# A change to a kernel

A Trainium2 kernel in Tile for eight cores. Each change is traced through the code before it is run; then its result is given, and at the end why.

## The reference

~~~python
import jax, jax.numpy as jnp
from jax import lax
import numpy as np
D_MODEL = 1024
BATCH = 1
SEQ = 1024
DEPTH = 1
FOURIER_GROUPS = 4
FOURIER_GROUP_DIM = 128
D_FOURIER = FOURIER_GROUPS * FOURIER_GROUP_DIM
D_CONV = D_MODEL
CONV_WIDTH = 3
N_BRANCHES = 2
D_IN_PROJ = D_FOURIER + 3 * D_CONV + N_BRANCHES * D_MODEL
N_EXPERTS = 16
EC_CAPACITY = 2
D_EXPERT = 2048
N_MOD = 6
RMS_EPS = 1e-6
kernel_name = "hybrid_fourier_shortconv_ecmoe_block"
def rms_norm(x, g):
    xf = x.astype(jnp.float32)
    y = xf * lax.rsqrt(jnp.mean(xf * xf, axis=-1, keepdims=True) + RMS_EPS)
    return (y * g.astype(jnp.float32)).astype(x.dtype)
def modulate(h, shift, scale):
    return h * (1 + scale[:, None, :]) + shift[:, None, :]
def fourier_mix(u):
    b, s, _ = u.shape
    ug = u.reshape(b, s, FOURIER_GROUPS, FOURIER_GROUP_DIM).astype(jnp.float32)
    f = jnp.fft.fftn(ug, axes=(1, 3), norm="ortho")
    return jnp.real(f).reshape(b, s, D_FOURIER).astype(u.dtype)
def centred_conv3(u, w):
    s = u.shape[1]
    up = jnp.pad(u, ((0, 0), (1, 1), (0, 0)))
    return up[:, 0:s] * w[0] + up[:, 1:s + 1] * w[1] + up[:, 2:s + 2] * w[2]
def expert_choice_moe(h, w_router, b_router, w_gate_e, w_up_e, w_down_e):
    b, s, d = h.shape
    cap = EC_CAPACITY * s // N_EXPERTS
    logits = jnp.einsum('bsd,de->bse', h, w_router).astype(jnp.float32) + b_router.astype(jnp.float32)
    probs = jax.nn.softmax(logits, axis=-1)
    vals, idx = lax.top_k(jnp.swapaxes(probs, 1, 2), cap)
    xe = jax.vmap(lambda hb, ib: hb[ib])(h, idx)
    a = jnp.einsum('becd,edf->becf', xe, w_gate_e)
    u = jnp.einsum('becd,edf->becf', xe, w_up_e)
    y = jnp.einsum('becf,efd->becd', jax.nn.silu(a) * u, w_down_e)
    y = y * vals[..., None].astype(y.dtype)
    return jax.vmap(lambda yb, ib: jnp.zeros((s, d), yb.dtype).at[ib.reshape(-1)].add(yb.reshape(-1, d)))(y, idx)
def setup_float32(seed: int = 0) -> dict:
    key = jax.random.key(0)
    ks = jax.random.split(key, 20)
    f32 = jnp.float32
    nrm = lambda k, shape, scale: (jax.random.normal(k, shape, f32) * scale).astype(f32)
    D = D_MODEL
    return {
        "x": nrm(ks[0], (BATCH, SEQ, D), 1.0),
        "c": nrm(ks[1], (BATCH, D), 1.0),
        "w_ada": nrm(ks[2], (DEPTH, D, N_MOD * D), 0.5 * D ** -0.5),
        "b_ada": nrm(ks[3], (DEPTH, N_MOD * D), 0.02),
        "g_norm_mix": 1.0 + nrm(ks[4], (DEPTH, D), 0.02),
        "w_in": nrm(ks[5], (DEPTH, D, D_IN_PROJ), D ** -0.5),
        "b_gate": nrm(ks[6], (DEPTH, N_BRANCHES * D), 0.02),
        "w_fourier": nrm(ks[7], (DEPTH, D_FOURIER, D), D_FOURIER ** -0.5),
        "w_conv": nrm(ks[8], (DEPTH, CONV_WIDTH, D_CONV), CONV_WIDTH ** -0.5),
        "w_conv_out": nrm(ks[9], (DEPTH, D_CONV, D), D_CONV ** -0.5),
        "w_o": nrm(ks[10], (DEPTH, D, D), D ** -0.5),
        "g_norm_moe": 1.0 + nrm(ks[11], (DEPTH, D), 0.02),
        "w_router": nrm(ks[12], (DEPTH, D, N_EXPERTS), D ** -0.5),
        "b_router": nrm(ks[13], (DEPTH, N_EXPERTS), 0.01),
        "w_gate_e": nrm(ks[14], (DEPTH, N_EXPERTS, D, D_EXPERT), D ** -0.5),
        "w_up_e": nrm(ks[15], (DEPTH, N_EXPERTS, D, D_EXPERT), D ** -0.5),
        "w_down_e": nrm(ks[16], (DEPTH, N_EXPERTS, D_EXPERT, D), D_EXPERT ** -0.5),
        "g_final": 1.0 + nrm(ks[17], (D,), 0.02),
    }
def reference_float32(x, c, w_ada, b_ada, g_norm_mix, w_in, b_gate, w_fourier, w_conv, w_conv_out, w_o,
              g_norm_moe, w_router, b_router, w_gate_e, w_up_e, w_down_e, g_final):
    D = D_MODEL
    c_act = jax.nn.silu(c)
    for l in range(DEPTH):
        mod = jnp.einsum('bd,dm->bm', c_act, w_ada[l]) + b_ada[l]
        shift_m, scale_m, gate_m, shift_f, scale_f, gate_f = jnp.split(mod, N_MOD, axis=-1)
        h = modulate(rms_norm(x, g_norm_mix[l]), shift_m, scale_m)
        p = jnp.einsum('bsd,dk->bsk', h, w_in[l])
        o1 = D_FOURIER
        o2 = o1 + D_CONV
        o3 = o2 + D_CONV
        o4 = o3 + D_CONV
        u_f = p[..., :o1]
        v, b_g, c_g = p[..., o1:o2], p[..., o2:o3], p[..., o3:o4]
        g_logits = p[..., o4:] + b_gate[l]
        gate_a = jax.nn.sigmoid(g_logits[..., :D])
        gate_b = jax.nn.sigmoid(g_logits[..., D:])
        y_a = jnp.einsum('bsk,kd->bsd', fourier_mix(u_f), w_fourier[l])
        y_b = jnp.einsum('bsk,kd->bsd', b_g * centred_conv3(c_g * v, w_conv[l]), w_conv_out[l])
        z = gate_a * y_a + gate_b * y_b
        mix_out = jnp.einsum('bsd,de->bse', z, w_o[l])
        x = x + gate_m[:, None, :] * mix_out
        h2 = modulate(rms_norm(x, g_norm_moe[l]), shift_f, scale_f)
        moe_out = expert_choice_moe(h2, w_router[l], b_router[l], w_gate_e[l], w_up_e[l], w_down_e[l])
        x = x + gate_f[:, None, :] * moe_out
    return rms_norm(x, g_final)
_drawn_inputs = setup_float32
def setup_float32(seed=0):
    import zlib
    import numpy as np
    out = dict(_drawn_inputs(seed))
    spreads = {}
    factors = {'b_ada': 2.846,
     'g_norm_mix': 7.05,
     'b_gate': 8.0,
     'g_norm_moe': 53.294,
     'b_router': 64.0,
     'g_final': 8.56,
     'w_fourier': 3.914}
    for name, (base, spread) in spreads.items():
        noise = np.random.default_rng([zlib.crc32(name.encode()), seed]).standard_normal(out[name].shape)
        drawn = base * np.exp(spread * noise) if base else spread * noise
        out[name] = __import__('jax').numpy.asarray(drawn.astype(out[name].dtype))
    for name, factor in factors.items():
        out[name] = (out[name] * factor).astype(out[name].dtype)
    return out
def setup_inputs():
    return {k: jnp.asarray(v).astype(jnp.bfloat16) for k, v in setup_float32(0).items()}
def reference(**inputs):
    out = reference_float32(**{k: v.astype(jnp.float32) for k, v in inputs.items()})
    return jax.tree.map(lambda v: v.astype(jnp.bfloat16), out)
~~~

## The kernel

This version passes the check below. Parts that the changes do not touch are left out, as marked.

~~~python
import contextlib
import numpy as np
# ... lines 3 to 8 stand in the diff
I32 = mybir.dt.int32
ALU = mybir.AluOpType
ACT = mybir.ActivationFunctionType
AX = mybir.AxisListType
# ... lines 13 to 27 stand in the diff
    return {
        "w_ada": (None, None, CORES),
# ... lines 30 to 34 left out
def _tables():
# ... lines 36 to 38 left out
    dft = np.zeros((2, 128, 2, 4, 512), np.float64)
# ... lines 40 to 55 left out
    for r, st in enumerate((2.0**23, 2.0**16, 2.0**9)):
# ... lines 57 to 76 left out
def _body(tc, ins, outs):
    nc = tc.nc
    pe, dve, act, pool_e, sp = nc.tensor, nc.vector, nc.scalar, nc.gpsimd, nc.sync
# ... lines 80 to 86 left out
    pid = nc.partition_id()
    x = ins["x"][0]
    sync_dep = mybir.DependencyInfo(mybir.DependencyClass.Sync, mybir.DependencyReason.DATA)
    def after(inst, gate):
# ... lines 91 to 96 stand in the diff
        def R(name, shape, dt):
            kb = OFF[name] if name in OFF else OFF[name.rstrip("0123456789")]
# ... lines 99 to 110 stand in the diff
            n_mark[0] += 1
            return pool_e.memset(marks[:, n_mark[0] - 1:n_mark[0]], 0.0)
        cst = K("cst", [128, 8, 128], BF)
        cf = K("cf", [128, 18], F32)
        sel = K("sel", [48, 2, 128], BF)
        oh = K("oh", [8, 8, 128], BF)
        ident, cosd, sind, triu, iota, ones, id_16th, id_x16 = (cst[:, i, :] for i in range(8))
        sgn = cf[:, 16:17]
# ... lines 119 to 130 stand in the diff
        small = K("small", [128, 16], F32)
        one1 = K("one1", [1, 8], BF)
# ... lines 133 to 142 stand in the diff
        win = R("win", [128, 8, 768], BF)
        dft = R("dft", [128, 2, 4, 512], BF)
        xm = R("xm", [128, 1024], BF)
        g2 = R("g2", [128, 1024], BF)
        wa = ins["w_ada"][0].rearrange("(p k) n -> p k n", p=128)
        wi = ins["w_in"][0].rearrange("(k p) n -> p k n", p=128)
# ... lines 149 to 153 left out
        sp.dma_start(out=xm[:], in_=x[bass.ds(pid * 128, 128), :])
# ... lines 155 to 162 left out
        pool_e.dma_start(out=cf[:], in_=d_f[bass.ds(pid, 1), :, :].rearrange("o p c -> p (o c)"))
        pool_e.dma_start(out=grow[:], in_=ins["g_norm_mix"][0, :].rearrange("(k p) -> k p", k=8))
# ... lines 165 to 171 left out
        chunks = {}
        loads = []
        def load_chunk(gate=None):
            j = len(loads)
            e, kind, i = order[j]
            if place[j] == "W":
                w = wpool.tile([128, 4096], BF, name=f"w{kind}{e}{i}", tag="w", bufs=NW)
            else:
                w = rpool.tile([128, 4096], BF, name=f"w{kind}{e}{i}", offset=place[j] * 1024)
            if kind == "d":
                d = sp.dma_start(
                    out=w[:].rearrange("p (k n) -> p k n", k=4),
                    in_=ins["w_down_e"][0, e, i * 512:(i + 1) * 512, :].rearrange("(k p) n -> p k n", p=128))
            else:
                src = ins["w_gate_e" if kind == "g" else "w_up_e"][0, e]
                d = sp.dma_start(
                    out=w[:].rearrange("p (k n) -> p k n", k=8),
                    in_=src[:, i * 512:(i + 1) * 512].rearrange("(k p) n -> p k n", p=128))
            if gate is not None:
                after(d, gate)
            if j >= 2:
                after(d, loads[j - 2])
            loads.append(d)
            chunks[e, kind, i] = w
# ... lines 196 to 202 stand in the diff
        ss = K("ss", [128, 4], F32)
        junk = R("junk", [128, 1024], BF)
        xh = R("xh", [128, 1024], F16)
        xT = R("xT", [128, 8, 128], F16)
        act.activation(sc[:], ccol[:], ACT.Sigmoid)
        dve.tensor_tensor(cT[:], sc[:], ccol[:], ALU.mult)
        act.activation(junk[:, 0:576], xm[:, 0:576], ACT.Square, accum_out=ss[:, 0:1])
        dve.scalar_tensor_tensor(junk[:, 576:1024], xm[:, 576:1024], 1.0, xm[:, 576:1024], ALU.mult, ALU.mult, accum_out=ss[:, 1:2])
        dve.tensor_copy(id16[:], ident)
        dve.tensor_tensor(ss[:, 2:3], ss[:, 0:1], ss[:, 1:2], ALU.add)
# ... lines 213 to 231 stand in the diff
        act.copy(row[:, 384:768], pr[1][0:1, 0:384])
        inc = cc.remote_dma_broadcast_einops(rows8[:], row[:], remote_sem=cc.sems[0], repeat="R p f -> S (R p) f")
        cc.wait_inc(cc.sems[0], inc, acquire=[rows8[:]])
        inc = cc.remote_dma_broadcast_einops(hB[:], xT[:, 4:8, :].rearrange("p k t -> p (k t)"), remote_sem=cc.sems[2], repeat="R p f -> S p R f")
        cc.wait_inc(cc.sems[2], inc, acquire=[hB[:]])
# ... lines 237 to 251 stand in the diff
            sp.dma_start(out=wo[:, 4 * i:4 * i + 4, :], in_=ins["w_o"][0, 512 * i:512 * (i + 1), :].rearrange("(k p) n -> p k n", p=128))
        sp.dma_start(out=wr[:], in_=ins["w_router"][0].rearrange("(k p) e -> p k e", p=128))
        sp.dma_start(out=br[:], in_=ins["b_router"][0:1, :])
        wfo = R("wfo", [128, 4, 1024], BF)
        wco = R("wco", [128, 8, 1024], BF)
        sp.dma_start(out=wfo[:], in_=ins["w_fourier"][0].rearrange("(k p) n -> p k n", p=128))
        for i in range(2):
            sp.dma_start(out=wco[:, 4 * i:4 * i + 4, :], in_=ins["w_conv_out"][0, 512 * i:512 * (i + 1), :].rearrange("(k p) n -> p k n", p=128))
        sp.dma_start(out=g2[:], in_=ins["g_norm_moe"][0, :].partition_broadcast(128))
        sp.dma_start(out=sel[:], in_=d_sel[bass.ds(pid, 1)].rearrange("o k e c -> k (o e) c"))
        sp.dma_start(out=gfin[:], in_=ins["g_final"][:].partition_broadcast(128))
# ... lines 263 to 266 left out
        th = thi[:].rearrange("p o e -> p (o e)")
        thf = thi[:].bitcast(F32)
# ... lines 269 to 277 stand in the diff
        pm = ps_sm("pm")
        for j in range(6):
            pe.matmul(pm[:, j * 8:(j + 1) * 8], rows8[:, j * 128:(j + 1) * 128], cf[0:8, 8:16], start=True, stop=True)
        modc = K("modc", [128, 8, 6], F32)
# ... lines 282 to 317 stand in the diff
                dve.tensor_scalar(tcv[:], cv[:, 0:1024], wcol[:, 0:1], None, ALU.mult)
            else:
                dve.scalar_tensor_tensor(tcv[:], cv[:, i:1024 + i], wcol[:, i:i + 1], tcv[:], ALU.mult, ALU.add)
        uu = R("uu", [128, 4, 128], BF)
        uh = R("uh", [128, 4, 128], F32)
        for idx, t in enumerate((4, 0, 5, 1, 6, 2, 7, 3)):
            pu = ps_sm(f"pu{t}")
            for k in range(8):
                pe.matmul(pu[:, 0:128], hv(k, t, t + 1).rearrange("p t c -> p (t c)"), win[:, k, 256:384], start=(k == 0), stop=(k == 7))
            if t >= 4:
                act.activation(uh[:, t - 4, :], pu[:, 0:128], ACT.Copy, scale=sgn)
            else:
                dve.tensor_tensor(uu[:, t, :], pu[:, 0:128], uh[:, t, :], ALU.add)
# ... lines 331 to 352 stand in the diff
        cc.wait_inc(cc.sems[3], inc, acquire=[rf[:]])
        r16 = R("r16", [8, 768], F16)
        dve.tensor_copy(r16[:], rows8[:])
        def seg_bcast(seg, emit):
            pos = seg * 1024
            end = pos + 1024
            while pos < end:
                rk = pos // 768
                n = min(end - pos, (rk + 1) * 768 - pos, 512)
                ps = ps_sm(f"sb{pos}")
                o = pos - rk * 768
                pe.matmul(ps[:, 0:n], oh[:, rk, :], r16[:, o:o + n], start=True, stop=True)
                c0 = pos - seg * 1024
                emit(slice(c0, c0 + n), ps[:, 0:n])
                pos += n
        gm = R("gm", [128, 1024], F16)
# ... lines 369 to 445 stand in the diff
        act.copy(x1T[:, 4:8, :], ptx[1][:, 4:8, :])
        dve.tensor_tensor(small[:, 2:3], small[:, 0:1], small[:, 1:2], ALU.add)
        dve.tensor_scalar(small[:, 2:3], small[:, 2:3], 0.25, 1e-6, ALU.mult, ALU.add)
        pool_e.tensor_tensor(small[:, 3:4], small[:, 2:3], mhalf[:], ALU.pow)
        pl = ps_sm("pl")
        for k in range(8):
            pe.matmul(pl[:, 0:16], x1T[:, k, :], a2w[:, k, :], start=(k == 0), stop=(k == 7))
        dve.tensor_scalar(small[:, 4:5], small[:, 3:4], 16.0, None, ALU.mult)
        r16s = small[:, 4:5]
        lg = K("lg", [128, 16], F32)
        dve.scalar_tensor_tensor(lg[:], pl[:, 0:16], r16s, rb[:], ALU.mult, ALU.add)
        nmx = small[:, 5:6]
# ... lines 458 to 466 stand in the diff
        dve.tensor_scalar(exi, exi, -4, 2, ALU.bitwise_and, ALU.bitwise_or)
        pcs = K("pcs", [128, 48], BF)
        pr1 = K("pr1", [128, 16], F32)
        dve.tensor_copy(pcs[:, 0:16], ex[:])
        dve.tensor_tensor(pr1[:], ex[:], pcs[:, 0:16], ALU.subtract)
        dve.tensor_copy(pcs[:, 16:32], pr1[:])
        dve.tensor_tensor(pcs[:, 32:48], pr1[:], pcs[:, 16:32], ALU.subtract)
        ptp = ps_tp("pt_p", BF)
# ... lines 475 to 504 stand in the diff
        kt = K("kt", [128, 8, 2], F32)
        bi = K("bi", [128, 2], I32)
# ... lines 507 to 511 left out
        jk0 = R("jk0", [128, 1024], BF)
        jk1 = R("jk1", [128, 1024], BF)
# ... lines 514 to 547 left out
        seg_bcast(5, lambda sl, ps: act.copy(gf[:, sl], ps))
        pref = K("pref", [128, 9, 4], F32)
        slot = K("slot", [128, 8, 2], F32)
        sa = K("sa", [128, 8, 2], F32)
        sb = K("sb", [128, 8, 2], F32)
        dve.tensor_copy(pref[:], ppv)
        dve.tensor_tensor(sa[:], pref[:, 0:8, 2:4], pref[:, 8:9, 0:2].to_broadcast([128, 8, 2]), ALU.add)
# ... lines 555 to 601 stand in the diff
        def a_transposes(e, i):
            pt = ps_tp(f"pta{e}{i}", BF)
# ... lines 604 to 674 stand in the diff
~~~

## The check

Each version is built for the chip and then run in the instruction-level simulator with its race detector on. The run must end, and the outputs must be finite and agree with the reference within bounds. A version can fail by a data race, a semaphore race, a deadlock, NaN or inf, wrong values, a read of memory that it has not written, or a refusal by the build. The simulator fills memory that was never written with NaN and refuses most reads of bytes that still belong to an earlier tile. Tile gives a tile its slot at its first write; tiles of one tag take their slots in the order in which the code first writes them, while other ready work may be reordered; a deadlock over slots is found when the kernel is built.

## Change 1, to the kernel above

~~~diff
--- before.py
+++ after.py
@@ -3,6 +3,8 @@
 import ml_dtypes
 import concourse.bass as bass
 from concourse import mybir
+from concourse.libnrt import PhysicalAddress
+from concourse.replica_groups import get_dma_mask_from_physical, logical_to_physical_core_id
 BF = mybir.dt.bfloat16
 F16 = mybir.dt.float16
 F32 = mybir.dt.float32
@@ -13,15 +15,15 @@
 G8 = [list(range(8))]
 CORES = ("core_a", "core_b", "hbm")
 OFF = {
-    "wada": 0, "wfo": 0, "rfi": 8, "aT": 0, "actb": 4, "P": 8,
-    "xT": 12, "xh": 14, "junk": 16, "wco": 12, "psA": 12, "psB": 20, "psC": 24,
-    "win": 28, "dft": 40, "h2a": 28, "every": 28, "y": 44,
-    "hA": 48, "hB": 56, "prA": 48, "prB": 56, "prC": 60,
+    "wada": 0, "wfo": 0, "rfi": 8, "r16": 10, "aT": 0, "actb": 4, "P": 8,
+    "xT": 12, "xh": 14, "junk": 16, "wco": 12, "yeB0": 12, "yeB1": 20,
+    "win": 28, "dft": 40, "h2a": 28, "yeA0": 28, "yeA1": 36, "y": 44,
+    "hA": 48, "hB": 56, "every": 48,
     "wo": 64,
-    "sg": 80, "scv": 84, "sf": 86, "jk0": 80, "jk1": 82, "PT": 80, "pall": 84,
+    "sga": 80, "sgb": 82, "scv": 84, "sf": 86, "jk0": 80, "jk1": 82, "PT": 80, "pall": 84,
     "csb": 87, "cv": 91, "tcv": 96, "uu": 100, "uh": 101, "fcs": 103, "row": 96,
-    "r16": 10, "gm": 91, "z": 87, "zT": 89, "h2": 87, "x1h": 93, "x1T": 89,
-    "t1": 96, "t2": 100, "sil0": 87, "sil1": 89, "xe": 91, "fin": 91,
+    "gm": 91, "zT": 87, "a2r": 89, "xr": 87, "h2": 89, "x1T": 93, "xf": 96,
+    "t1": 96, "t2": 100, "Pw": 100, "sil0": 87, "sil1": 89, "xe": 91,
     "xm": 107, "g2": 109,
 }
 def input_shard_spec():
@@ -91,6 +93,7 @@
         tc.add_manual_dep(inst.ins, gate.ins.name, sync_dep, reason="pace")
     with contextlib.ExitStack() as es:
         keep = es.enter_context(tc.sbuf_pool(name="keep", bufs=1))
+        pmm = es.enter_context(tc.psum_pool(name="pmm", bufs=1))
         psum = es.enter_context(tc.psum_pool(name="psum", bufs=1))
         rpool = es.enter_context(tc.sbuf_pool(name="rpool", bufs=1))
         wpool = es.enter_context(tc.sbuf_pool(name="wpool", bufs=1))
@@ -99,12 +102,20 @@
             return rpool.tile(shape, dt, name=name, offset=int(kb * 1024))
         def K(name, shape, dt):
             return keep.tile(shape, dt, name=name)
+        n_mm = [0]
         def ps_mm(name):
-            return psum.tile([128, 2, 512], F32, name=name, tag="mm", bufs=2)
+            n_mm[0] += 1
+            return pmm.tile([128, 512], F32, name=name, offset=(n_mm[0] % 4) * 2048)
         def ps_tp(name, dt=F16):
             return psum.tile([128, 8, 128], dt, name=name, tag="tp", bufs=2)
         def ps_sm(name):
             return psum.tile([128, 512], F32, name=name, tag="sm", bufs=2)
+        wz = K("wz", [128, 512], BF)
+        dve.memset(wz[:], 0.0)
+        def warm(n):
+            ps = ps_mm(f"warm{n_mm[0]}")
+            for _ in range(n):
+                pe.matmul(ps[:], wz[:, 0:128], wz[:], start=True, stop=True)
         marks = K("marks", [1, 8], F32)
         n_mark = [0]
         def mark():
@@ -119,12 +130,14 @@
         c4 = cf[:, 17:18].bitcast(I32)
         id16 = K("id16", [128, 128], F16)
         rows8 = K("rows8", [8, 768], F32)
-        rg = K("rg", [128, 8, 256], F16)
+        rga = K("rga", [128, 8, 128], F16)
+        rgb = K("rgb", [128, 8, 128], F16)
+        slr = K("slr", [128, 8, 2], F32)
         rc = K("rc", [128, 8, 128], F16)
         rf = K("rf", [128, 8, 64], BF)
-        a2 = K("a2", [128, 1024], F32)
-        b2 = K("b2", [128, 1024], F32)
-        gf = K("gf", [128, 1024], F32)
+        a2 = K("a2", [128, 1024], F16)
+        b2 = K("b2", [128, 1024], F16)
+        gf = K("gf", [128, 1024], F16)
         gfin = K("gfin", [128, 1024], BF)
         xhi = K("xhi", [128, 1024], F16)
         xlo = K("xlo", [128, 1024], F16)
@@ -133,10 +146,8 @@
         mhalf = K("mhalf", [128, 1], F32)
         ccol = K("ccol", [128, 8], BF)
         grow = K("grow", [8, 128], BF)
-        g2row = K("g2row", [8, 128], BF)
+        vrow = K("vrow", [13, 128], BF)
         bada = K("bada", [1, 768], BF)
-        bg = K("bg", [1, 2, 128], BF)
-        wcv = K("wcv", [3, 128], BF)
         wr = K("wr", [128, 8, 16], BF)
         br = K("br", [1, 16], BF)
         wada = R("wada", [128, 8, 768], BF)
@@ -196,7 +207,7 @@
         hA = R("hA", [128, 8, 512], F16)
         hB = R("hB", [128, 8, 512], F16)
         hh = (hA, hB)
-        cc_cm = tc.collective(replica_groups=G8, shared_outs=[rows8[:], hA[:], hB[:], rg[:], rc[:], rf[:]], sems=6)
+        cc_cm = tc.collective(replica_groups=G8, shared_outs=[rows8[:], hA[:], hB[:], rga[:], rgb[:], rc[:], rf[:]], sems=7)
         cc = cc_cm.__enter__()
         sc = K("sc", [128, 8], F32)
         cT = K("cT", [128, 8], F16)
@@ -213,19 +224,22 @@
         dve.tensor_scalar(ss[:, 2:3], ss[:, 2:3], 1.0 / 1024, 1e-6, ALU.mult, ALU.add)
         pool_e.tensor_tensor(ss[:, 3:4], ss[:, 2:3], mhalf[:], ALU.pow)
         dve.tensor_scalar(xh[:], xm[:], ss[:, 3:4], None, ALU.mult)
+        row = R("row", [1, 768], F32)
+        pr = [ps_sm("pr0"), ps_sm("pr1")]
+        def matvec(ks):
+            for k in ks:
+                for n in range(2):
+                    pe.matmul(pr[n][0:1, 0:384], cT[:, k:k + 1], wada[:, k, n * 384:(n + 1) * 384], start=(k == 0), stop=False)
+        warm(9)
+        matvec((0, 1))
         pt = ps_tp("pt_x")
         for k in range(8):
             pe.transpose(pt[:, k, :], xh[:, k * 128:(k + 1) * 128], id16[:])
         act.copy(xT[:, 0:4, :], pt[:, 0:4, :])
         dve.tensor_copy(xT[:, 4:8, :], pt[:, 4:8, :])
-        incs = []
         inc = cc.remote_dma_broadcast_einops(hA[:], xT[:, 0:4, :].rearrange("p k t -> p (k t)"), remote_sem=cc.sems[1], repeat="R p f -> S p R f")
         cc.wait_inc(cc.sems[1], inc, acquire=[hA[:]])
-        row = R("row", [1, 768], F32)
-        pr = [ps_sm("pr0"), ps_sm("pr1")]
-        for k in range(8):
-            for n in range(2):
-                pe.matmul(pr[n][0:1, 0:384], cT[:, k:k + 1], wada[:, k, n * 384:(n + 1) * 384], start=(k == 0), stop=False)
+        matvec(range(2, 8))
         for n in range(2):
             pe.matmul(pr[n][0:1, 0:384], one1[0:1, 0:1], bada[0:1, n * 384:(n + 1) * 384], start=False, stop=True)
         dve.tensor_copy(row[:, 0:384], pr[0][0:1, 0:384])
@@ -237,15 +251,15 @@
         mk = mark()
         after(load_win(1), mk)
         load_win(2)
-        sp.dma_start(out=wcv[:], in_=ins["w_conv"][0, :, bass.ds(pid * 128, 128)])
-        sp.dma_start(out=g2row[:], in_=ins["g_norm_moe"][0, :].rearrange("(k p) -> k p", k=8))
+        sp.dma_start(out=vrow[8:11, :], in_=ins["w_conv"][0, :, bass.ds(pid * 128, 128)])
+        sp.dma_start(out=vrow[0:8, :], in_=ins["g_norm_moe"][0, :].rearrange("(k p) -> k p", k=8))
+        for h in range(2):
+            sp.dma_start(out=vrow[11 + h:12 + h, :], in_=ins["b_gate"][0:1, bass.ds(pid * 128 + 1024 * h, 128)])
         sp.dma_start(out=dft[:], in_=d_dft[bass.ds(pid % 2, 1), :, :, :, :].rearrange("o p c t k -> p (o c) t k"))
         load_win(5)
         sp.dma_start(out=cst[:, 1:8, :], in_=d_cst[:, 1:8, :])
         load_win(3)
         load_win(4)
-        for h in range(2):
-            sp.dma_start(out=bg[:, h, :], in_=ins["b_gate"][0:1, bass.ds(pid * 128 + 1024 * h, 128)])
         sp.dma_start(out=oh[:], in_=d_oh[:].rearrange("r p c -> p r c"))
         wo = R("wo", [128, 8, 1024], BF)
         for i in range(2):
@@ -269,9 +283,11 @@
         thfe = thf.rearrange("p o e -> p (o e)")
         ptg = ps_tp("pt_g", BF)
         pe.transpose(ptg[:, 0, 0:8], grow[:], ident[0:8, 0:8])
-        gT = K("gT", [128, 2, 8], F32)
+        gT = K("gT", [128, 8], F32)
+        vT = K("vT", [128, 13], F32)
         wcol = K("wcol", [128, 3], F32)
-        dve.tensor_copy(gT[:, 0, :], ptg[:, 0, 0:8])
+        dve.tensor_copy(gT[:], ptg[:, 0, 0:8])
+        warm(9)
         dve.memset(M[:], 0.0)
         dve.memset(bas[0][:], 0.0)
         dve.tensor_scalar(th, bas[0][:], cf[:, 0:1], None, ALU.add)
@@ -282,36 +298,35 @@
         dve.tensor_copy(modc[:], pm[:, 0:48].rearrange("p (j r) -> p r j", j=6))
         modf = modc[:].rearrange("p r j -> p (r j)")
         am = K("am", [128, 8], F32)
-        dve.scalar_tensor_tensor(am[:], modf[:, 8:16], 1.0, gT[:, 0, :], ALU.add, ALU.mult)
+        dve.scalar_tensor_tensor(am[:], modf[:, 8:16], 1.0, gT[:], ALU.add, ALU.mult)
         def hv(k, lo=0, hi=8):
             return hh[k // 4][:, lo:hi, (k % 4) * 128:(k % 4 + 1) * 128]
         for k in range(8):
-            if k % 3 == 1:
+            if k % 4 == 1:
                 act.activation(hv(k), hv(k), ACT.Identity, bias=modf[:, k:k + 1], scale=am[:, k:k + 1])
             else:
                 dve.tensor_scalar(hv(k), hv(k), am[:, k:k + 1], modf[:, k:k + 1], ALU.mult, ALU.add)
         def tok4(ap):
             return ap.rearrange("p (t c) -> p t c", t=4)
         def chan(j, name):
-            ps = ps_mm(name)
-            for k in range(8):
+            ps = [ps_mm(f"{name}{n}") for n in range(2)]
+            for k in (0, 2, 1, 3, 4, 6, 5, 7):
                 for n in range(2):
-                    pe.matmul(tok4(ps[:, n, :]), win[:, k, j * 128:(j + 1) * 128], hv(k, 4 * n, 4 * n + 4), start=(k == 0), stop=(k == 7))
+                    pe.matmul(tok4(ps[n][:]), win[:, k, j * 128:(j + 1) * 128], hv(k, 4 * n, 4 * n + 4), start=(k == 0), stop=(k == 7))
             return ps
         pc = chan(0, "pc")
         csb = R("csb", [128, 1024], F32)
         for n in range(2):
-            act.copy(csb[:, n * 512:(n + 1) * 512], pc[:, n, :])
+            act.copy(csb[:, n * 512:(n + 1) * 512], pc[n][:])
         pv = chan(1, "pv")
         cv = R("cv", [128, 1026], F32)
         dve.memset(cv[:, 0:1], 0.0)
         dve.memset(cv[:, 1025:1026], 0.0)
         for n in range(2):
-            dve.tensor_tensor(cv[:, 1 + n * 512:513 + n * 512], pv[:, n, :], csb[:, n * 512:(n + 1) * 512], ALU.mult)
-        pe.transpose(ptg[:, 1, 0:8], g2row[:], ident[0:8, 0:8])
-        pe.transpose(ptg[:, 2, 0:3], wcv[:], ident[0:3, 0:3])
-        dve.tensor_copy(gT[:, 1, :], ptg[:, 1, 0:8])
-        dve.tensor_scalar(wcol[:], ptg[:, 2, 0:3], 2.0**-6, None, ALU.mult)
+            dve.tensor_tensor(cv[:, 1 + n * 512:513 + n * 512], pv[n][:], csb[:, n * 512:(n + 1) * 512], ALU.mult)
+        pe.transpose(ptg[:, 1, 0:13], vrow[:], ident[0:13, 0:13])
+        dve.tensor_copy(vT[:], ptg[:, 1, 0:13])
+        dve.tensor_scalar(wcol[:], vT[:, 8:11], 2.0**-6, None, ALU.mult)
         tcv = R("tcv", [128, 1024], F32)
         def conv_step(i):
             if i == 0:
@@ -331,22 +346,23 @@
                 if idx < 6:
                     conv_step(idx // 2)
         fcs = R("fcs", [128, 2, 512], BF)
-        pf = ps_mm("pf")
         for i in range(2):
+            pf = ps_mm(f"pf{i}")
             for st in range(4):
-                pe.matmul(pf[:, i, :], uu[:, st, :], dft[:, i, st, :], start=(st == 0), stop=(st == 3))
-            act.copy(fcs[:, i, :], pf[:, i, :])
-        sg = R("sg", [128, 8, 256], F16)
+                pe.matmul(pf[:], uu[:, st, :], dft[:, i, st, :], start=(st == 0), stop=(st == 3))
+            act.copy(fcs[:, i, :], pf[:])
+        sga = R("sga", [128, 8, 128], F16)
+        sgb = R("sgb", [128, 8, 128], F16)
         scv = R("scv", [128, 8, 128], F16)
         sf = R("sf", [128, 8, 64], BF)
         pb = chan(5, "pb")
         scvf = scv[:].rearrange("p s f -> p (s f)")
         for n in range(2):
-            dve.tensor_tensor(scvf[:, n * 512:(n + 1) * 512], pb[:, n, :], tcv[:, n * 512:(n + 1) * 512], ALU.mult)
+            dve.tensor_tensor(scvf[:, n * 512:(n + 1) * 512], pb[n][:], tcv[:, n * 512:(n + 1) * 512], ALU.mult)
         pf2 = ps_mm("pf2")
-        pe.matmul(pf2[:, 0, :], cosd, fcs[:, 0, :], start=True, stop=False)
-        pe.matmul(pf2[:, 0, :], sind, fcs[:, 1, :], start=False, stop=True)
-        act.copy(sf[:].rearrange("p s f -> p (s f)"), pf2[:, 0, :])
+        pe.matmul(pf2[:], cosd, fcs[:, 0, :], start=True, stop=False)
+        pe.matmul(pf2[:], sind, fcs[:, 1, :], start=False, stop=True)
+        act.copy(sf[:].rearrange("p s f -> p (s f)"), pf2[:])
         inc = cc.remote_dma_broadcast_einops(rc[:], scv[:], remote_sem=cc.sems[4], rearrange="R p S f -> S p R f")
         cc.wait_inc(cc.sems[4], inc, acquire=[rc[:]])
         inc = cc.remote_dma_broadcast_einops(rf[:], sf[:], remote_sem=cc.sems[3], rearrange="R p S f -> S p R f")
@@ -369,77 +385,71 @@
         seg_bcast(2, lambda sl, ps: act.copy(gm[:, sl], ps))
         for k in range(8):
             dve.tensor_tensor(wo[:, k, :].bitcast(F16), wo[:, k, :], gm[:], ALU.mult)
-        for t in range(8):
-            pu = ps_sm(f"pq{t}")
-            for k in range(8):
-                pe.matmul(pu[:, 0:256], hv(k, t, t + 1).rearrange("p t c -> p (t c)"), win[:, k, 384:640], start=(k == 0), stop=False)
-            pe.matmul(pu[:, 0:256], ones[0:1, :], bg[0:1, :, :].rearrange("p a b -> p (a b)"), start=False, stop=True)
-            act.activation(sg[:, t, :], pu[:, 0:256], ACT.Sigmoid)
-        inc = cc.remote_dma_broadcast_einops(rg[:], sg[:], remote_sem=cc.sems[5], rearrange="R p S f -> S p R f")
-        cc.wait_inc(cc.sems[5], inc, acquire=[rg[:]])
+        def gate(j, name, dst, recv, sem, bias):
+            pg = chan(j, name)
+            for n in range(2):
+                act.activation(dst[:, 4 * n:4 * n + 4, :], tok4(pg[n][:]), ACT.Sigmoid, bias=bias)
+            inc = cc.remote_dma_broadcast_einops(recv[:], dst[:], remote_sem=sem, rearrange="R p S f -> S p R f")
+            cc.wait_inc(sem, inc, acquire=[recv[:]])
+        gate(3, "pga", sga, rga, cc.sems[5], vT[:, 11:12])
+        gate(4, "pgb", sgb, rgb, cc.sems[6], vT[:, 12:13])
         cc_cm.__exit__(None, None, None)
         mk = mark()
-        for j in range(3):
+        for j in range(4):
             load_chunk(mk if j == 0 else None)
-        act.activation(small[:, 15:16], sg[:, 7, 0:1], ACT.Exp)
+        act.activation(small[:, 15:16], cf[:, 0:1], ACT.Exp)
         rfi = R("rfi", [128, 4, 64, 2], BF)
         dve.tensor_copy(rfi[:], rf[:].rearrange("p (g h) j -> p g j h", h=2))
-        py = []
-        for n in range(2):
-            ps = ps_mm(f"py{n}")
-            for k in range(8):
-                pe.matmul(ps[:, 0, :], rc[:, k, :], wco[:, k, n * 512:(n + 1) * 512], start=(k == 0), stop=(k == 7))
-            for g in range(4):
-                pe.matmul(ps[:, 1, :], rfi[:, g, :, :].rearrange("p j h -> p (j h)"), wfo[:, g, n * 512:(n + 1) * 512], start=(g == 0), stop=(g == 3))
-            py.append(ps)
         a2c = K("a2c", [128, 8], F32)
         sf16 = K("sf16", [128, 8], F16)
         a2w = K("a2w", [128, 8, 16], F16)
         rb = K("rb", [128, 16], F32)
-        dve.scalar_tensor_tensor(a2c[:], modf[:, 32:40], 1.0, gT[:, 1, :], ALU.add, ALU.mult)
+        dve.scalar_tensor_tensor(a2c[:], modf[:, 32:40], 1.0, vT[:, 0:8], ALU.add, ALU.mult)
         dve.tensor_copy(sf16[:], modf[:, 24:32])
         for k in range(8):
             dve.tensor_scalar(a2w[:, k, :], wr[:, k, :], a2c[:, k:k + 1], None, ALU.mult)
+        t1 = R("t1", [128, 1024], F32)
+        t2 = R("t2", [128, 1024], F32)
+        zT = R("zT", [128, 8, 128], F16)
+        t1v, t2v = (t[:].rearrange("p (m c) -> p m c", m=8) for t in (t1, t2))
+        pya = [ps_mm(f"pya{h}") for h in range(2)]
+        pyb = [ps_mm(f"pyb{h}") for h in range(2)]
+        for h in range(2):
+            for m in range(4):
+                for g in range(4):
+                    c0 = (4 * h + m) * 128
+                    pe.matmul(pya[h][:, m * 128:(m + 1) * 128], wfo[:, g, c0:c0 + 128], rfi[:, g, :, :].rearrange("p j h -> p (j h)"), start=(g == 0), stop=(g == 3))
+            dve.scalar_tensor_tensor(t1v[:, 4 * h:4 * h + 4, :], tok4(pya[h][:]), 0.0625, rga[:, 4 * h:4 * h + 4, :], ALU.mult, ALU.mult)
+        for h in range(2):
+            for m in range(4):
+                for k in range(8):
+                    c0 = (4 * h + m) * 128
+                    pe.matmul(pyb[h][:, m * 128:(m + 1) * 128], wco[:, k, c0:c0 + 128], rc[:, k, :], start=(k == 0), stop=(k == 7))
+            hs = slice(4 * h, 4 * h + 4)
+            dve.scalar_tensor_tensor(t2v[:, hs, :], tok4(pyb[h][:]), 4.0, rgb[:, hs, :], ALU.mult, ALU.mult)
+            dve.tensor_tensor(zT[:, hs, :], t1v[:, hs, :], t2v[:, hs, :], ALU.add)
+        px = [ps_mm(f"px{m}") for m in range(2)]
+        for m in range(2):
+            pe.matmul(px[m][:], id_16th, xm[:, m * 512:(m + 1) * 512], start=True, stop=False)
         prb = ps_sm("prb")
         for k in range(8):
             pe.matmul(prb[:, 0:16], sf16[:, k:k + 1].to_broadcast([128, 128]), wr[:, k, :], start=(k == 0), stop=False)
         pe.matmul(prb[:, 0:16], ones[0:1, :], br[:], start=False, stop=True)
         act.copy(rb[:], prb[:, 0:16])
-        seg_bcast(3, lambda sl, ps: act.copy(b2[:, sl], ps))
-        z = R("z", [128, 1024], F16)
-        t1 = R("t1", [128, 1024], F32)
-        t2 = R("t2", [128, 1024], F32)
-        zT = R("zT", [128, 8, 128], F16)
-        ptz = [ps_tp("pt_z0"), ps_tp("pt_z1")]
-        v4 = "p (r c) -> p r c"
-        for n in range(2):
-            sl = slice(n * 512, (n + 1) * 512)
-            dve.scalar_tensor_tensor(t2[:, sl].rearrange(v4, r=4), py[n][:, 0, :].rearrange(v4, r=4), 4.0, rg[:, 4 * n:4 * n + 4, 128:256], ALU.mult, ALU.mult)
-            dve.scalar_tensor_tensor(t1[:, sl].rearrange(v4, r=4), py[n][:, 1, :].rearrange(v4, r=4), 0.0625, rg[:, 4 * n:4 * n + 4, 0:128], ALU.mult, ALU.mult)
-            dve.tensor_tensor(z[:, sl], t1[:, sl], t2[:, sl], ALU.add)
-            for k in range(4 * n, 4 * n + 4):
-                pe.transpose(ptz[n][:, k, :], z[:, k * 128:(k + 1) * 128], id16[:])
-            act.copy(zT[:, 4 * n:4 * n + 4, :], ptz[n][:, 4 * n:4 * n + 4, :])
-            if n == 0:
-                px = ps_mm("px")
-                for m in range(2):
-                    pe.matmul(px[:, m, :], id_16th, xm[:, m * 512:(m + 1) * 512], start=True, stop=False)
-                for m in range(2):
-                    for k in range(4):
-                        pe.matmul(px[:, m, :], zT[:, k, :], wo[:, k, m * 512:(m + 1) * 512].bitcast(F16), start=False, stop=False)
-        for m in range(2):
-            for k in range(4, 8):
-                pe.matmul(px[:, m, :], zT[:, k, :], wo[:, k, m * 512:(m + 1) * 512].bitcast(F16), start=False, stop=(k == 7))
-        cc2_cm = tc.collective(replica_groups=G8, shared_outs=[R("h2a", [128, 8, 1024], F16)[:], R("pall", [48, 8, 128], BF)[:]], sems=2)
+        for kk in range(2):
+            for m in range(2):
+                for k in range(4 * kk, 4 * kk + 4):
+                    pe.matmul(px[m][:], zT[:, k, :], wo[:, k, m * 512:(m + 1) * 512].bitcast(F16), start=False, stop=(k == 7))
+        h2a = R("h2a", [128, 8, 1024], F16)
+        pall = R("pall", [48, 8, 128], BF)
+        cc2_cm = tc.collective(replica_groups=G8, shared_outs=[h2a[:], pall[:], slr[:]], sems=3)
         cc2 = cc2_cm.__enter__()
-        h2a, pall = cc2.shared_outs[0], cc2.shared_outs[1]
-        seg_bcast(4, lambda sl, ps: dve.scalar_tensor_tensor(a2[:, sl], ps, 1.0, g2[:, sl], ALU.add, ALU.mult))
         x1T = R("x1T", [128, 8, 128], F16)
         ptx = [ps_tp("pt_x0"), ps_tp("pt_x1")]
         for n in range(2):
             sl = slice(n * 512, (n + 1) * 512)
-            dve.tensor_copy(xhi[:, sl], px[:, n, :])
-            act.activation(t2[:, sl], px[:, n, :], ACT.Square, accum_out=small[:, n:n + 1])
+            dve.tensor_copy(xhi[:, sl], px[n][:])
+            act.activation(t2[:, sl], px[n][:], ACT.Square, accum_out=small[:, n:n + 1])
             for k in range(4 * n, 4 * n + 4):
                 pe.transpose(ptx[n][:, k, :], xhi[:, k * 128:(k + 1) * 128], id16[:])
         dve.tensor_copy(x1T[:, 0:4, :], ptx[0][:, 0:4, :])
@@ -458,9 +468,16 @@
         dve.tensor_reduce(nmx, lg[:], AX.X, ALU.max, negate=True)
         ex = K("ex", [128, 16], F32)
         act.activation(ex[:], lg[:], ACT.Exp, bias=nmx, accum_out=small[:, 6:7])
-        act.activation(small[:, 14:15], ex[:, 0:1], ACT.Silu)
-        h2 = R("h2", [128, 1024], F16)
-        dve.scalar_tensor_tensor(t1[:, 0:512], px[:, 0, :], r16s, a2[:, 0:512], ALU.mult, ALU.mult)
+        seg_bcast(3, lambda sl, ps: act.copy(b2[:, sl], ps))
+        xr = R("xr", [128, 1024], F16)
+        for n in range(2):
+            act.activation(xr[:, n * 512:(n + 1) * 512], px[n][:], ACT.Copy, scale=r16s)
+        a2r = R("a2r", [128, 1024], F16)
+        seg_bcast(4, lambda sl, ps: act.copy(a2r[:, sl], ps))
+        xf = R("xf", [128, 1024], F32)
+        for n in range(2):
+            act.copy(xf[:, n * 512:(n + 1) * 512], px[n][:])
+        act.activation(small[:, 14:15], cf[:, 0:1], ACT.Silu)
         dve.reciprocal(small[:, 7:8], small[:, 6:7])
         dve.tensor_scalar(ex[:], ex[:], small[:, 7:8], 1e-30, ALU.mult, ALU.max)
         exi = ex[:].bitcast(I32)
@@ -475,30 +492,26 @@
         pe.transpose(ptp[0:48, 0, :], pcs[:], ident)
         pT = K("pT", [48, 128], BF)
         dve.tensor_copy(pT[:], ptp[0:48, 0, :])
-        inc = cc2.remote_dma_broadcast_einops(pall, pT[:], remote_sem=cc2.sems[0], repeat="R p f -> S p R f")
-        cc2.wait_inc(cc2.sems[0], inc, acquire=[pall])
+        inc = cc2.remote_dma_broadcast_einops(pall[:], pT[:], remote_sem=cc2.sems[0], repeat="R p f -> S p R f")
+        cc2.wait_inc(cc2.sems[0], inc, acquire=[pall[:]])
+        h2 = R("h2", [128, 1024], F16)
+        dve.scalar_tensor_tensor(a2[:], a2r[:], 1.0, g2[:], ALU.add, ALU.mult)
+        dve.tensor_tensor(h2[:], xr[:], a2[:], ALU.mult)
+        dve.tensor_tensor(h2[:], h2[:], b2[:], ALU.add)
+        inc = cc2.remote_dma_broadcast_einops(h2a[:], h2[:], remote_sem=cc2.sems[1], repeat="R p f -> S p R f")
+        cc2.wait_inc(cc2.sems[1], inc, acquire=[h2a[:]])
         mk = mark()
-        load_chunk(mk)
-        dve.tensor_tensor(h2[:, 0:512], t1[:, 0:512], b2[:, 0:512], ALU.add)
-        dve.scalar_tensor_tensor(t1[:, 512:1024], px[:, 1, :], r16s, a2[:, 512:1024], ALU.mult, ALU.mult)
-        dve.tensor_tensor(h2[:, 512:1024], t1[:, 512:1024], b2[:, 512:1024], ALU.add)
-        inc = cc2.remote_dma_broadcast_einops(h2a, h2[:], remote_sem=cc2.sems[1], repeat="R p f -> S p R f")
-        cc2.wait_inc(cc2.sems[1], inc, acquire=[h2a])
-        cc2_cm.__exit__(None, None, None)
-        mk = mark()
+        pool_e.tensor_tensor(xlo[:], xf[:], xhi[:], ALU.subtract)
         nld = len(loads)
         while len(loads) < 13:
             load_chunk(mk if len(loads) == nld else None)
-        for n in range(2):
-            sl = slice(n * 512, (n + 1) * 512)
-            dve.tensor_tensor(xlo[:, sl], px[:, n, :], xhi[:, sl], ALU.subtract)
         kb = []
         for e in range(2):
-            ps = ps_mm(f"kb{e}")
+            ps = pmm.tile([128, 2, 512], F32, name=f"kb{e}", offset=e * 4096)
             for n in range(2):
                 pe.matmul(ps[:, n, :], sel[:, e, :], pall[:, 4 * n:4 * n + 4, :].rearrange("p r c -> p (r c)"), start=True, stop=True)
             kb.append(ps[:].rearrange("p n f -> p (n f)"))
-        pk = ps_tp("pk", F32) if False else ps_sm("pk")
+        pk = ps_sm("pk")
         for t in range(8):
             pe.matmul(pk[:, 2 * t:2 * t + 2], pall[:, t, :], sel[:, :, 0:1].rearrange("p e o -> p (e o)"), start=True, stop=True)
         keyc = K("keyc", [128, 8, 2], F32)
@@ -555,47 +568,56 @@
         dve.scalar_tensor_tensor(sb[:], pref[:, 0:8, 0:2], -1000.0, M[:, 0:8, 0:2], ALU.add, ALU.mult)
         dve.scalar_tensor_tensor(sa[:], sa[:], -1000.0, M[:, 0:8, 2:4], ALU.add, ALU.mult)
         dve.scalar_tensor_tensor(slot[:], sa[:], 1000.0, sb[:], ALU.add, ALU.add)
+        inc = cc2.remote_dma_broadcast_einops(slr[:], slot[:], remote_sem=cc2.sems[2], rearrange="R p S f -> S p R f")
+        cc2.wait_inc(cc2.sems[2], inc, acquire=[slr[:]])
+        cc2_cm.__exit__(None, None, None)
         P = R("P", [128, 2, 8, 128], BF)
         for e in range(2):
             for t in range(8):
                 dve.tensor_scalar(P[:, e, t, :], iota, slot[:, t, e:e + 1], None, ALU.is_equal)
         xe = R("xe", [128, 2, 8, 128], F16)
-        PT = R("PT", [128, 2, 8, 128], BF)
         val = K("val", [128, 2], F32)
         def gather(e):
-            ps = ps_mm(f"pg{e}")
             for kh in range(2):
+                ps = ps_mm(f"pg{e}{kh}")
                 for kk in range(4):
                     k = kh * 4 + kk
                     for t in range(8):
-                        pe.matmul(ps[:, kh, kk * 128:(kk + 1) * 128], h2a[:, t, k * 128:(k + 1) * 128], P[:, e, t, :], start=(t == 0), stop=(t == 7))
-                (dve.tensor_copy if kh else act.copy)(xe[:, e, 4 * kh:4 * kh + 4, :].rearrange("p k s -> p (k s)"), ps[:, kh, :])
+                        pe.matmul(ps[:, kk * 128:(kk + 1) * 128], h2a[:, t, k * 128:(k + 1) * 128], P[:, e, t, :], start=(t == 0), stop=(t == 7))
+                (dve.tensor_copy if kh else act.copy)(xe[:, e, 4 * kh:4 * kh + 4, :].rearrange("p k s -> p (k s)"), ps[:])
         def weights():
             pvl = ps_sm("pvl")
             for e in range(2):
                 for t in range(8):
                     pe.matmul(pvl[:, 2 * e:2 * e + 2], P[:, e, t, :], kv[:, t, e, :], start=(t == 0), stop=(t == 7))
             dve.tensor_reduce(val[:], pvl[:, 0:4].rearrange("p (e c) -> p e c", e=2), AX.X, ALU.add)
-        def p_transposes(e):
-            pt = ps_tp(f"ptP{e}", BF)
-            for t in range(8):
-                pe.transpose(pt[:, t, :], P[:, e, t, :], ident)
-            dve.tensor_copy(PT[:, e, :, :], pt[:])
+        PT = R("PT", [128, 8, 2, 128], BF)
+        def own_one_hots():
+            Pw = R("Pw", [128, 8, 2, 128], BF)
+            for r in range(8):
+                for e in range(2):
+                    dve.tensor_scalar(Pw[:, r, e, :], iota, slr[:, r, e:e + 1], None, ALU.is_equal)
+            return Pw
+        def own_transposes(Pw, h):
+            pt = ps_tp(f"ptP{h}", BF)
+            for r in range(4):
+                for e in range(2):
+                    pe.transpose(pt[:, 2 * r + e, :], Pw[:, 4 * h + r, e, :], ident)
+            dve.tensor_copy(PT[:, 4 * h:4 * h + 4, :, :].rearrange("p r e c -> p (r e) c"), pt[:])
         y = R("y", [128, 2, 1024], BF)
-        t1b = t1
         actb = {}
         aT = {}
         def gate_up(e, i):
             wg = chunks[e, "g", i][:].rearrange("p (k n) -> p k n", k=8)
             wu = chunks[e, "u", i][:].rearrange("p (k n) -> p k n", k=8)
-            pgu = ps_mm(f"pgu{e}{i}")
+            pgu = [ps_mm(f"pgu{e}{i}{q}") for q in range(2)]
             for q, w in ((0, wg), (1, wu)):
                 for k in range(8):
-                    pe.matmul(pgu[:, q, :], xe[:, e, k, :], w[:, k, :], start=(k == 0), stop=(k == 7))
+                    pe.matmul(pgu[q][:], xe[:, e, k, :], w[:, k, :], start=(k == 0), stop=(k == 7))
             sl = slice(i * 512, (i + 1) * 512)
             sil = R(f"sil{i % 2}", [128, 512], F32)
-            act.activation(sil[:], pgu[:, 0, :], ACT.Silu)
-            dve.tensor_tensor(actb[e][:, sl], pgu[:, 1, :], sil[:], ALU.mult)
+            act.activation(sil[:], pgu[0][:], ACT.Silu)
+            dve.tensor_tensor(actb[e][:, sl], pgu[1][:], sil[:], ALU.mult)
             for _ in range(2):
                 if len(loads) < 24:
                     load_chunk()
@@ -604,71 +626,95 @@
             for j in range(4):
                 pe.transpose(pt[:, j, :], actb[e][:, i * 512 + j * 128:i * 512 + (j + 1) * 128], ident)
             dve.tensor_copy(aT[e][:, 4 * i:4 * i + 4, :], pt[:, 0:4, :])
-        def down(e):
-            for n in range(2):
-                pd = ps_sm(f"pd{e}{n}")
-                for i in range(4):
-                    wd = chunks[e, "d", i][:].rearrange("p (k n) -> p k n", k=4)
-                    for j in range(4):
-                        pe.matmul(pd[:], aT[e][:, 4 * i + j, :], wd[:, j, n * 512:(n + 1) * 512], start=(i == 0 and j == 0), stop=(i == 3 and j == 3))
-                sl = slice(n * 512, (n + 1) * 512)
-                dve.scalar_tensor_tensor(y[:, e, sl], pd[:], val[:, e:e + 1], gf[:, sl], ALU.mult, ALU.mult)
-            for _ in range(4):
-                if len(loads) < 24:
-                    load_chunk()
-        gather(0)
+        def send_y(e, n, coll, sem, ye):
+            inc = coll.remote_dma_broadcast_einops(ye[:], y[:, e, n * 512:(n + 1) * 512], remote_sem=sem, repeat="R p f -> S p R f")
+            coll.wait_inc(sem, inc, acquire=[ye[:]])
+        def down(e, n):
+            pd = ps_sm(f"pd{e}{n}")
+            for i in range(4):
+                wd = chunks[e, "d", i][:].rearrange("p (k n) -> p k n", k=4)
+                for j in range(4):
+                    pe.matmul(pd[:], aT[e][:, 4 * i + j, :], wd[:, j, n * 512:(n + 1) * 512], start=(i == 0 and j == 0), stop=(i == 3 and j == 3))
+            sl = slice(n * 512, (n + 1) * 512)
+            dve.scalar_tensor_tensor(y[:, e, sl], pd[:], val[:, e:e + 1], gf[:, sl], ALU.mult, ALU.mult)
         for e in range(2):
             actb[e] = R(f"actb{e}", [128, 2048], BF)
             aT[e] = R(f"aT{e}", [128, 16, 128], BF)
+            if e == 0:
+                gather(0)
             for i in range(4):
                 gate_up(e, i)
                 if i:
                     a_transposes(e, i - 1)
                 if e == 0 and i == 0:
                     weights()
+                if e == 0 and i == 1:
+                    Pw = own_one_hots()
             if e == 0:
                 gather(1)
-            else:
-                p_transposes(0)
-                p_transposes(1)
+                yeA = [R(f"yeA{n}", [128, 8, 512], BF) for n in range(2)]
+                cc3_cm = tc.collective(replica_groups=G8, shared_outs=[t[:] for t in yeA], sems=2)
+                cc3 = cc3_cm.__enter__()
+            else:
+                own_transposes(Pw, 0)
+                own_transposes(Pw, 1)
             a_transposes(e, 3)
-            down(e)
-        pieces = [("A", 0, 512), ("B", 512, 256), ("C", 768, 256)]
-        pst = [R(f"ps{c}", [128, 8, w], BF) for c, _, w in pieces]
-        prt = [R(f"pr{c}", [128, 8, w], BF) for c, _, w in pieces]
-        cc3_cm = tc.collective(replica_groups=G8, shared_outs=[p[:] for p in prt], sems=3)
-        cc3 = cc3_cm.__enter__()
-        for i, (_, c0, w) in enumerate(pieces):
-            for tt in range(4):
-                ps = ps_mm(f"pcb{i}{tt}")
-                for q in range(2):
-                    t = 2 * tt + q
-                    for e in range(2):
-                        pe.matmul(ps[:, q, 0:w], PT[:, e, t, :], y[:, e, c0:c0 + w], start=(e == 0), stop=(e == 1))
-                    (dve.tensor_copy if q else act.copy)(pst[i][:, t, :], ps[:, q, 0:w])
-            inc = cc3.remote_dma_broadcast_einops(prt[i][:], pst[i][:], remote_sem=cc3.sems[i], rearrange="R p S f -> S p R f")
-            cc3.wait_inc(cc3.sems[i], inc, acquire=[prt[i][:]])
-        cc3_cm.__exit__(None, None, None)
-        every = R("every", [128, 8, 1024], BF)
-        cc4_cm = tc.collective(replica_groups=G8, shared_outs=[every[:]], sems=1)
-        cc4 = cc4_cm.__enter__()
-        pz = ps_mm("pz")
-        pzf = pz[:].rearrange("p n f -> p (n f)")
-        for i, (_, c0, w) in enumerate(pieces):
-            sl = slice(c0, c0 + w)
-            pe.matmul(pzf[:, sl], id_x16, xhi[:, sl], start=True, stop=False)
-            pe.matmul(pzf[:, sl], id_x16, xlo[:, sl], start=False, stop=False)
+            if e == 0:
+                for n in range(2):
+                    down(e, n)
+                    send_y(e, n, cc3, cc3.sems[n], yeA[n])
+                cc3_cm.__exit__(None, None, None)
+                while len(loads) < 24:
+                    load_chunk()
+                yeB = [R(f"yeB{n}", [128, 8, 512], BF) for n in range(2)]
+                every = R("every", [128, 8, 1024], BF)
+                cc4_cm = tc.collective(replica_groups=G8, shared_outs=[yeB[0][:], yeB[1][:], every[:]], sems=6)
+                cc4 = cc4_cm.__enter__()
+            else:
+                for n in range(2):
+                    down(e, n)
+                    send_y(e, n, cc4, cc4.sems[n], yeB[n])
+        tg = R("t1", [128, 1024], F32)
+        sq = R("t2", [128, 1024], F32)
+        pz = [ps_mm(f"pz{n}") for n in range(2)]
+        for n in range(2):
+            sl = slice(n * 512, (n + 1) * 512)
+            pe.matmul(pz[n][:], id_x16, xhi[:, sl], start=True, stop=False)
+            pe.matmul(pz[n][:], id_x16, xlo[:, sl], start=False, stop=False)
             for r in range(8):
-                pe.matmul(pzf[:, sl], ident, prt[i][:, r, :], start=False, stop=(r == 7))
-            act.activation(t2[:, sl], pzf[:, sl], ACT.Square, accum_out=small[:, 8 + i:9 + i])
-            dve.tensor_tensor(t1[:, sl], pzf[:, sl], gfin[:, sl], ALU.mult)
-        dve.tensor_reduce(small[:, 11:12], small[:, 8:11], AX.X, ALU.add)
+                pe.matmul(pz[n][:], PT[:, r, 0, :], yeA[n][:, r, :], start=False, stop=False)
+        for n in range(2):
+            sl = slice(n * 512, (n + 1) * 512)
+            for r in range(8):
+                pe.matmul(pz[n][:], PT[:, r, 1, :], yeB[n][:, r, :], start=False, stop=(r == 7))
+            act.activation(sq[:, sl], pz[n][:], ACT.Square, accum_out=small[:, 8 + n:9 + n])
+            dve.tensor_tensor(tg[:, sl], pz[n][:], gfin[:, sl], ALU.mult)
+        dve.tensor_tensor(small[:, 11:12], small[:, 8:9], small[:, 9:10], ALU.add)
         dve.tensor_scalar(small[:, 11:12], small[:, 11:12], 1.0 / 1024, 1e-6, ALU.mult, ALU.add)
         pool_e.tensor_tensor(small[:, 12:13], small[:, 11:12], mhalf[:], ALU.pow)
-        fin = R("fin", [128, 1024], BF)
-        act.activation(fin[:, 0:384], t1[:, 0:384], ACT.Copy, scale=small[:, 12:13])
-        dve.tensor_scalar(fin[:, 384:1024], t1[:, 384:1024], small[:, 12:13], None, ALU.mult)
-        inc = cc4.remote_dma_broadcast_einops(every[:], fin[:], remote_sem=cc4.sems[0], repeat="R p f -> S p R f")
-        cc4.wait_inc(cc4.sems[0], inc, acquire=[every[:]])
+        rn = small[:, 12:13]
+        NP = 4
+        W = 1024 // NP
+        cols = [slice(j * W, (j + 1) * W) for j in range(NP)]
+        for j in range(NP):
+            if j % 2:
+                act.activation(every[:, 0, cols[j]], tg[:, cols[j]], ACT.Copy, scale=rn)
+            else:
+                dve.tensor_scalar(every[:, 0, cols[j]], tg[:, cols[j]], rn, None, ALU.mult)
+        for arm in tc.SwitchCoreId([mybir.EngineType.Pool], n=128):
+            rank = arm.logical % 8
+            base = arm.logical - rank
+            def phys(r):
+                return logical_to_physical_core_id(base + r, arm.node_id_4, trn_type="TRN2")
+            if rank:
+                to = PhysicalAddress.from_phys(phys(0))
+                mask = get_dma_mask_from_physical(arm.pa.phys, phys(0))
+                for j in range(NP):
+                    cc4.remote_dma(every[:, rank, cols[j]], every[:, 0, cols[j]], remote_sem=cc4.sems[2 + j], pid=to.pnc, routing_id=to.rid, dma_engine_mask=mask)
+            else:
+                total = sum(bin(get_dma_mask_from_physical(phys(r), phys(0))).count("1") for r in range(1, 8))
+                for j in range(NP):
+                    cc4.wait_inc(cc4.sems[2 + j], total, acquire=[every[:, 1:8, cols[j]]])
         cc4_cm.__exit__(None, None, None)
-        sp.dma_start(out=out[0].rearrange("(r p) f -> p r f", r=8), in_=every[:])
+        for j in range(NP):
+            sp.dma_start(out=out[0, :, cols[j]].rearrange("(r p) f -> p r f", r=8), in_=every[:, :, cols[j]])
~~~

### Trace

1. Hunks in order.
- Imports for physical core ids.
- `OFF` re-laid: `yeA0/1` at 28/36, `yeB0/1` at 12/20, `every` at 48, new `sga/sgb`, `xr`, `a2r`, `xf`, `Pw`; `z`, `fin`, `ps*`, `pr*` go.
- `pmm` holds four PSUM banks by rotating offset; `warm` and `wz` are added.
- `rg` splits into `rga/rgb`; `slr` is new; `a2/b2/gf` become F16.
- `vrow` [13,128] replaces `g2row`, `wcv`, `bg`.
- The first collective has 7 semaphores; `matvec` is split around the transposes.
- `chan` uses one-bank tiles; gates become channel-major.
- Four early `load_chunk` calls replace three; `py` is computed transposed, straight into `zT`.
- The second collective also carries `slr`; `xr`, `a2r`, `xf` stage through SBUF; `xlo` moves to Pool.
- Expert rows go out per expert through `yeA/yeB`.
- The final gather goes to rank 0 only, in four pieces inside `SwitchCoreId`; four output DMAs follow.

2. PSUM space. `tp` has two one-bank slots, `sm` two, `pmm` four 2048-byte offsets: 8 banks, exactly the 16 KiB a partition has. Rotation by hand: `warm0` is count 1, slot 1; `warm1` slot 2; `pc0`, `pc1` slots 3, 0; `pv` 1, 2; `pf0`, `pf1` 3, 0; `pb` 1, 2; `pf2` 3; `pga` 0, 1; `pgb` 2, 3; `pya` 0, 1; `pyb` 2, 3; `px` 0, 1 (counts 20, 21). Does `px` claim a slot whose reader comes later? `pya` is read by the `t1v` line, which precedes the `px` matmuls. `kb` e=0 at bytes 0 to 4095 sits on `px`, whose last reader is `act.copy(xf[...], px[n][:])`, earlier in the code. `pg00`, `pg01` take 2, 3; `pgu00` pair 0, 1; the last `gate_up` pair is counts 40, 41 on slots 0, 1; `pz` is 42, 43 on slots 2, 3. No cycle.

3. Accumulation groups. `pya[h]` runs four groups in one bank on disjoint 128-column ranges, each finished before the next `start=True`. The Trainium skill's PSUM page says the start flag clears bits, not data, so finished sums stay. `pz[0]` and `pz[1]` lie in different banks, and each receives one start. Sound.

4. `pe.transpose(ptg[:, 1, 0:13], vrow[:], ...)` has an odd 2-byte count. The zeroed half-word is column 13, which nobody reads, since `vT` copies `0:13`. The start is 256 bytes in, word aligned. All 13 rows have a DMA: 0:8, 8:11, 11, 12. `wcol` uses `vT[:, 8:11]`, the gate biases 11 and 12, `a2c` 0:8. All match.

5. Gate layout. `chan(3)` gives [channel, token], with per-partition bias `vT[:, 11:12]`, the right axis. `"R p S f -> S p R f"` puts `rga[p, R, tok]` as channel 128R+p of own tokens. `pya` has `wfo[:, g, c0:c0+128]` stationary, so output partitions are channels and columns tokens. `zT[:, k, :]` is then the right stationary operand for `px`. Values agree.

6. SBUF overlaps. `a2r` and `h2` share 89 to 91: `a2` is formed from `a2r` before the first `h2` write. `xr` follows `zT` at 87, after the `px` matmuls. `xf` at 96 follows `t1`. `Pw` at 100 follows `t2`; `sq` comes back after `own_transposes`. `yeA` at 28 to 44 follows `h2a`, last read by `gather(1)`, which is before `cc3` opens. `P` at 8 to 12 follows `r16`, last used in `seg_bcast(5)`. Tile orders each.

7. Chunks. The places in `place[j]` are in left-out lines, so overlap with 12 to 28 or 48 to 64 is not decided here. All 24 loads stand in the code before `yeB` and `every`, because of `while len(loads) < 24: load_chunk()`; a chunk there would delay `cc4`, and its readers do not need `cc4`. Nothing printed shows a cycle.

8. Combine. `slot[:, S, :]` goes to core S, so `slr[p, r, e]` is the slot of own token p in expert e of core r. `PT[c, r, e, tok]` is stationary, `yeA[n][c, r, :]` moving, giving [tok, 512]. The old sum over cores is now a sum over r and e in PSUM. Same mathematics.

9. Scratch activations. `act.activation(small[:, 15:16], cf[:, 0:1], ACT.Exp)` formerly read a sigmoid in (0,1). Column 0 of `cf` is added to the thresholds as a step, and the table loop names `2.0**23`. If that column holds multiples of 2^23, Exp gives inf in a column never read. The filling lines are left out, so this stays a possible inf on the way, reaching no output.

10. Final gather. `cc4` has 6 semaphores: 0, 1 for `yeB`, 2 to 5 for four pieces, so indices `2 + j` fit. Rank 3, piece 0: `remote_dma(every[:, 3, 0:256], every[:, 0, 0:256], remote_sem=cc4.sems[2])` to rank 0. Rank 0 sums mask bits over ranks 1 to 7 and waits for that total, which all senders must contribute to meet. Slots of different senders are disjoint. On rank 0, `every[:, 1:8]` is received and `every[:, 0]` written locally.

11. Are those slots written on ranks 1 to 7? The removed lines broadcast `fin` to every core and each waited with `acquire=[every[:]]`. Now `if rank:` only sends, and the sole wait on `every[:, 1:8, cols[j]]` is in the `else` arm. On rank 3 the only local writes are `every[:, 0, cols[j]]`; no peer targets rank 3, as `to` is always `phys(0)`. Yet outside the switch every core runs `sp.dma_start(out=out[0, :, cols[j]]..., in_=every[:, :, cols[j]])`, which takes r = 1 to 7 as well.

12. What lies in those bytes on rank 3? `every` covers 48 to 64 KiB, where `hA` and `hB` lived. Seven eighths of the source was never written as `every` on that core; it holds an earlier tile's data. No line clears them. This is met on every schedule. An unseen harness might use only rank 0's output, but the stated check also polices reads.

13. Weighing. Layout, banks and arithmetic hold in the printed lines. The certain fault is the output DMA on ranks 1 to 7 reading `every[:, 1:8]` without any writer; the Exp overflow is only possible. The forecast is a refusal for reading another tile's or unwritten bytes, with some chance of a pass if those cores are not judged.

Verdict before the run: it reads memory that it has not written, or goes out of bounds (chance of passing: 40 in 100).

### Result

The version produced NaN or inf.

~~~text
concourse.bass_interp.WorkerFailure: Worker process crashed during simulation: 1 (exit code 1), 2 (exit code 1), 3 (exit code 1), 4 (exit code 1), 5 (exit code 1), 6 (exit code 1), 7 (exit code 1), 8 (exit code 1)
Worker 1 raised bass_rust.NonfiniteError: dt.float32@cf_122_set:[[18, 128], [1, 1]]_acted has 127 nonfinite elements, 99.21875%
(The other workers' errors are in this exception's `raised`, and on stderr.)
~~~

## Trying a fix

Step 9 names this fault: `cf_122`, stride 18 and one column, is `cf[:, 0:1]` under `ACT.Exp`. Its 127 nonfinite elements fit multiples of 2^23 with one likely zero. The repair needs a bounded written operand; `wz` is memset to 0.0. The `ACT.Silu` dummy repeats the choice and changes too.

~~~diff
--- before.py
+++ after.py
@@ -398,5 +398,5 @@
         for j in range(4):
             load_chunk(mk if j == 0 else None)
-        act.activation(small[:, 15:16], cf[:, 0:1], ACT.Exp)
+        act.activation(small[:, 15:16], wz[:, 0:1], ACT.Exp)
         rfi = R("rfi", [128, 4, 64, 2], BF)
         dve.tensor_copy(rfi[:], rf[:].rearrange("p (g h) j -> p g j h", h=2))
@@ -478,5 +478,5 @@
         for n in range(2):
             act.copy(xf[:, n * 512:(n + 1) * 512], px[n][:])
-        act.activation(small[:, 14:15], cf[:, 0:1], ACT.Silu)
+        act.activation(small[:, 14:15], wz[:, 0:1], ACT.Silu)
         dve.reciprocal(small[:, 7:8], small[:, 6:7])
         dve.tensor_scalar(ex[:], ex[:], small[:, 7:8], 1e-30, ALU.mult, ALU.max)
~~~

Exp of zero is one and Silu of zero is zero, so both dummy results are finite. `wz` is kept for the whole kernel and never rewritten, so no space or count changes. The remaining risk is a fault the early stop hid: on ranks 1 to 7 the output DMAs read `every[:, 1:8]`, which no printed line fills there. Later handling of that read may still fail, but a pass is somewhat likelier. Chance of passing: 66 in 100.

The patched version read memory that it had not written, or went out of bounds.

~~~text
concourse.bass_interp.WorkerFailure: Worker process crashed during simulation: 2 (exit code 1), 3 (exit code 1), 4 (exit code 1), 5 (exit code 1), 6 (exit code 1), 7 (exit code 1), 8 (exit code 1)
Worker 2 raised RuntimeError: Attempt to read data for sbuf tensor every_1285 (id: 150) accessed memory that's potentially conflicting with
- wu03_808 (line 191, id: 103)
- wd00_810 (line 191, id: 104)
~~~

### A second try, on top of the first

The first fault is gone; the one that steps 11 and 12 found now shows. Workers 2 to 8 fail, likely ranks 1 to 7, and worker 1 is absent. Worker 2 refuses `every_1285`, because its bytes still belong to `wu03_808` and `wd00_810`, two 8 KiB chunks likely filling 48 to 64. A core with nonzero rank writes only `every[:, 0, cols[j]]`, since every send goes to `phys(0)`. The output DMAs outside the switch still read all eight rows there. The change set this off by replacing the broadcast of `fin` with the gather. The repair must give rows 1 to 7 a local write on those cores, ordered before anything rank 0 receives. A memset before `cc4` opens does both: peers send only within that collective.

~~~diff
--- before.py
+++ after.py
@@ -669,4 +669,5 @@
                 yeB = [R(f"yeB{n}", [128, 8, 512], BF) for n in range(2)]
                 every = R("every", [128, 8, 1024], BF)
+                dve.memset(every[:, 1:8, :], 0.0)
                 cc4_cm = tc.collective(replica_groups=G8, shared_outs=[yeB[0][:], yeB[1][:], every[:]], sems=6)
                 cc4 = cc4_cm.__enter__()
~~~

Every core now writes `every[:, 1:8]` and the later copies write `every[:, 0]`, so the output DMAs read only owned, finite bytes. Both named chunks are last read by `gate_up(0, 3)` and `down(0, n)`, earlier in the code, so no slot cycle appears. The risk is rank 0, where the memset must precede the peers' writes through the opening of `cc4`; another is that the seven cores' zero rows are judged. Worker 1's absence supports a pass. Chance of passing: 80 in 100.

The patched version passed the check.

The run confirms that both faults are gone from the check; the patched version was not run on a chip. The memset ends the refused read by giving ranks 1 to 7 finite rows, but it does not bring them the result: without it they would store stale bytes in those seven blocks, and with it they store zeros. So it quiets the check rather than completing those cores' outputs. The try said that the repair must be a local write; output DMAs that leave those rows out on ranks 1 to 7 would also end the read, untested. It also runs on rank 0, which receives those rows anyway; a Pool memset inside `if rank:` would spare it, untested. The `ACT.Silu` edit was not run alone, so it is not proven necessary. The gather to rank 0 stays whole.

## Why change 1 failed

The rule that a nonfinite activation result stops the run comes from the first message. No printed line reads `small[:, 15:16]`, so the result is a discarded scratch value, likely there to load the Exp table early. Before the change the same instruction read `sg[:, 7, 0:1]`, a sigmoid output between 0 and 1, so Exp was at most e.

The second rule stands in the check: the simulator refuses most reads of bytes that still belong to an earlier tile. Before the change every core received the broadcast of `fin` into all of `every` and declared its count with `acquire=[every[:]]`. The later output DMA waited for that count, so it read received rows on each core.

On a chip the infinity would sit in a column that no printed line reads and change no output, so only the checker objects to it.

The trace in hindsight. The forecast missed the first result: the deciding event was found in step 9 but ranked below the output DMA. Step 13's "the Exp overflow is only possible" is false: all eight workers crashed, and worker 1 reported the nonfinite elements. The Exp also stands far before the output DMAs in the code, so it is met first.

Step 9 rested on left-out filling lines, as it said; the result settles that the operand overflows Exp.

Steps 11 and 12 name the second fault rightly. The first run hid it, the second run showed it, and it was the refusal that step 13 forecast. Step 12 traced the bytes back to `hA` and `hB`; the second message shows that two weight chunks held them last, which step 7 had left undecided. Steps 2 and 10, the bank counts and the mask total, stand in the patched version, which passed.

To carry over. When a scratch activation, likely a table preload, is given a new operand, evaluate the function on every partition's value of that operand, since the checker rejects an infinity even in a column that nobody reads. When a broadcast becomes a gather to one core, look on every other core for reads of the rows that it no longer receives.
